# A change to a kernel

A Trainium2 kernel in raw Bass. Each change is traced through the code before it is run; then its result is given, and at the end why.

## The inputs

From the reference program:

~~~python
D_MODEL = 1024
BATCH = 1
SEQ = 512
DEPTH = 2
N_EVEN = (DEPTH + 1) // 2
N_ODD = DEPTH // 2
D_FF = 2816
POOL_WINDOWS = (2, 4, 8, 16)
POOL_GROUPS = len(POOL_WINDOWS)
POOL_DIM = D_MODEL // 2
POOL_GROUP_DIM = POOL_DIM // POOL_GROUPS
MLA_HEADS = 8
QK_NOPE_DIM = D_MODEL // 16
QK_ROPE_DIM = D_MODEL // 32
QK_HEAD_DIM = QK_NOPE_DIM + QK_ROPE_DIM
V_HEAD_DIM = D_MODEL // 16
Q_LORA_RANK = 3 * D_MODEL // 8
KV_LORA_RANK = D_MODEL // 4
ROPE_THETA = 10000.0
Q_BLOCK = 128
MIX_IN_EVEN = POOL_DIM + Q_LORA_RANK + KV_LORA_RANK + QK_ROPE_DIM
MIX_OUT_EVEN = POOL_DIM + MLA_HEADS * V_HEAD_DIM
CONV_DIM = D_MODEL
CONV_WIDTH = 3
NORM_EPS = 1e-6
DEPTH_2 = 1
MIX_WIDTH = D_MODEL
FNET_WIDTH = MIX_WIDTH // 2
FNET_GROUPS = 4
FNET_GROUP_DIM = FNET_WIDTH // FNET_GROUPS
HEAD_DIM = 64
N_Q_HEADS = (MIX_WIDTH - FNET_WIDTH) // HEAD_DIM
N_KV_HEADS = 2
GQA_GROUP = N_Q_HEADS // N_KV_HEADS
ATTN_WIDTH = N_Q_HEADS * HEAD_DIM
KV_WIDTH = N_KV_HEADS * HEAD_DIM
GRID_W = 64
def setup_inputs(seed=0):
    out = dict(first_inputs(seed))
    for name, value in second_inputs(seed + 1).items():
        if name != "x":
            out[name + "_2"] = value
    return out
def setup_inputs(seed=0):
    import zlib
    import numpy as np
    out = dict(_drawn_inputs(seed))
    spreads = {}
    factors = {'a_q_a_norm': 8.0,
     'a_kv_a_norm': 5.697,
     'a_q_head_norm': 8.0,
     'a_k_head_norm': 8.0,
     'ffn1_norm_2': 4.35,
     'mix_norm_2': 3.957,
     'fnet_b_2': 29.45,
     'q_norm_2': 8.0,
     'k_norm_2': 8.0,
     'ffn2_norm_2': 4.732}
    for name, (base, spread) in spreads.items():
        noise = np.random.default_rng([zlib.crc32(name.encode()), seed]).standard_normal(out[name].shape)
        drawn = base * np.exp(spread * noise) if base else spread * noise
        out[name] = __import__('jax').numpy.asarray(drawn.astype(out[name].dtype))
    for name, factor in factors.items():
        out[name] = (out[name] * factor).astype(out[name].dtype)
    return out
~~~

## The kernel

This version passes the check below. Parts that the changes do not touch are left out, as marked.

~~~python
from collections import namedtuple
from contextlib import ExitStack
import numpy as np
import concourse.bass as bass
from concourse import mybir
from concourse.alu_op_type import AluOpType as ALU
F = mybir.dt.float32
R = mybir.dt.float32r
ACT = mybir.ActivationFunctionType
AX = mybir.AxisListType.X
T = 512
D = 1024
KT = D // 128
# ... lines 14 to 20 left out
BLOCKED = 12
PLAIN_KS = (*range(BLOCKED), 20, 21)
# ... lines 23 to 39 left out
HERE = "here"
# ... lines 41 to 50 left out
class Waits:
    def __init__(self, e, counting):
        self.e, self.counting, self.seen = e, counting, {}
    def wait_ge(self, event, name):
        if name is HERE:
            value = event.n
        elif isinstance(name, int):
            value = name
        elif self.counting:
            value = event.value.get(name, 1)
        else:
            value = event.value[name]
        if value > self.seen.get(event, 0):
            self.seen[event] = value
            self.e.wait_ge(event.sem, value)
class Counting:
    def wait_ge(self, *a, **k):
        return self
# ... lines 69 to 74 left out
def rows_of(w, k0, k1, n0, n1):
    return w[k0:k1, n0:n1].rearrange("(k p) n -> p k n", p=min(128, k1 - k0))
def chunks(w, k0, k1, n0, n1, per=None):
# ... lines 78 to 80 left out
    for k in range(k0, k1, per * 128):
# ... lines 82 to 92 left out
def chunks_rest(wg, wu, parts):
    f = wg.shape[1]
    n = f - GROUPED
    return [([(0, (0, n), 0, rows_of(wg, k0, k1, GROUPED, f)), (0, (n, 2 * n), 0, rows_of(wu, k0, k1, GROUPED, f))],
             2 * n, (k1 - k0) // 128) for k0, k1 in parts]
def chunks_ffn(s, wg, wu, wd):
    got = chunks_rest(wg, wu, FIRST if s == 1 else REST)
    for n0 in range(0, GROUPED, 512):
        blocks = {}
        for kh in range(2):
            for name, w, k0 in (("B11", wg, 0), ("B12", wu, 0), ("B21", wg, 512), ("B22", wu, 512)):
                k = k0 + 256 * kh
                blocks[name, kh] = ([(0, (0, 512), 0, rows_of(w, k, k + 256, n0, n0 + 512))], 512, 2)
        got.append((s, n0 == 0, blocks))
    for t0, t1, per in DOWN:
        if t0 == 4:
            blocks = {}
            for kh in range(2):
                for name, k0, n0 in (("B11", 0, 0), ("B12", 0, 512), ("B21", 512, 0), ("B22", 512, 512)):
                    k = 128 * BLOCKED + k0 + 256 * kh
                    blocks[name, kh] = ([(0, (0, 512), 0, rows_of(wd, k, k + 256, n0, n0 + 512))], 512, 2)
            got.append((s, None, blocks))
        got += chunks(wd, 0, 128 * BLOCKED, 128 * t0, 128 * t1, per) + chunks(wd, GROUPED, wd.shape[0], 128 * t0, 128 * t1)
# ... lines 116 to 122 left out
def plan(stream):
# ... lines 124 to 138 left out
    for c in stream:
# ... lines 140 to 154 left out
        for name in UNITS:
            for kh in range(2):
                b11, b12, b21, b22 = (("raw", raw[b, kh]) for b in ("B11", "B12", "B21", "B22"))
                part = ("part", kh + (2 if first is None else 0))
                source, total = {
                    "t1": (b12, (b11, b12, None) if first is None or first and s in ADDED_FIRST else (b12, b11, ALU.add)), "t2": (part, (b22, b12, ALU.add)),
                    "t3": (b11, (part, b11, ALU.subtract)), "t4": (part, (b21, part, ALU.add if first and kh else None)),
# ... lines 162 to 170 left out
def weight_stream(a):
# ... lines 172 to 174 left out
    for n0, n1 in ((0, 256), (256, 512), (896, 1024), (1024, 1184), (512, 768), (768, 896)):
        got += chunks(wi, 0, D, n0, n1, 8 if n1 - n0 == 128 else 4)
# ... lines 177 to 183 left out
    for k0 in (0, 512):
        for n0 in range(256 if k0 == 0 else 0, D, 256):
            got += chunks(a["a_w_out"][0], k0, k0 + 512, n0, n0 + 256)
    for s, w, l in ((3, "ffn2", 0), (4, "ffn1", 1)):
        got += chunks_ffn(s, a[w + "_w_gate"][l], a[w + "_w_up"][l], a[w + "_w_down"][l])
    for m in range(KT):
        for part in (1, 2, 0):
            n0 = part * D + m * 128
            got += chunks(a["c_w_in"][0], 0, D, n0, n0 + 128, 8)
    got += chunks_down(a["c_w_out"][0], D)
    got += chunks_ffn(6, a["ffn2_w_gate"][1], a["ffn2_w_up"][1], a["ffn2_w_down"][1])
    got += chunks_ffn(7, a["ffn1_w_gate_2"], a["ffn1_w_up_2"], a["ffn1_w_down_2"])
    for n0, n1 in ((1024, 1280), (512, 1024), (0, 256), (256, 512)):
        got += chunks(a["w_in_2"], 0, D, n0, n1)
# ... lines 198 to 200 left out
    for k0 in (0, 512):
        for n0 in range(0, D, 256):
            got += chunks(a["w_out_2"], k0, k0 + 512, n0, n0 + 256)
    got += chunks_ffn(9, a["ffn2_w_gate_2"], a["ffn2_w_up_2"], a["ffn2_w_down_2"])
    return got
def build(nc, a, out):
    ctx = ExitStack()
    with ctx:
# ... lines 209 to 211 left out
        def sb(name, shape, dt):
# ... lines 213 to 215 left out
            return nc.alloc_sbuf_tensor_at(name, shape, dt, offset=at)
        mm, whi, act, wlo, dve, pool = (Event(sem(n)) for n in ("mm", "whi", "act", "wlo", "dve", "pool"))
# ... lines 218 to 221 left out
        turned_in = [Event(sem(f"turned_in{m}")) for m in range(6)]
        X = sb("X", [128, KT, T], F)
        Xh_at = -(-(place[0] - 128) // 256) * 256 + 128
        Xh = sb("Xh", [128, KT, T], R)
        Xl_at = -(-(place[0] - 128) // 256) * 256 + 128
        Xl = sb("Xl", [128, KT, T], R)
        raw = [sb(f"raw{i}", [128, CAP], F) for i in PLAIN]
        wh = [sb(f"wh{i}", [128, CAP], R) for i in PLAIN]
        wl = [sb(f"wl{i}", [128, CAP], R) for i in PLAIN]
# ... lines 231 to 234 left out
        identR = sb("identR", [128, 128], R)
        onesR = sb("onesR", [128, 128], R)
        maskR = sb("maskR", [128, 128], R)
# ... lines 238 to 241 left out
        sq_at = -(-(place[0] - 128) // 256) * 256 + 128
# ... lines 243 to 246 left out
        diag = sb("diag", [128, 2, T], R)
        r4h = sb("r4h", [128, 4], R)
        r4l = sb("r4l", [128, 4], R)
# ... lines 250 to 262 left out
        def at(name, shape, dt, offset):
            return nc.alloc_sbuf_tensor_at(name, shape, dt, offset=stage_at + offset)
        H = at("H", [128, 22, 4, 128], F, 0)
        Hrest = at("Hrest", [128, 4, 256], F, 20 * 2048)
        Qf = [at(f"Qf{j}", [128, 4, 256], F, 16384 + 4096 * j) for j in range(3)]
        Hl = at("Hl", [128, 22, T], R, 0)
        Sf = [at(f"Sf{j}", [128, 4, 256], F, 4096 * j) for j in range(4)]
        Sh = [at(f"Sh{j}", [128, 4, 256], R, 45056 + 8192 * j) for j in range(4)]
        Sl = [at(f"Sl{j}", [128, 4, 256], R, 49152 + 8192 * j) for j in range(4)]
        part = [at(f"part{j}", [128, CAP], F, 77824 + 4096 * j) for j in range(2)]
        part += [at("part2", [128, CAP], F, 90112), nc.alloc_sbuf_tensor_at("part3", [128, CAP], F, offset=acc_at)]
        totals = part
        Dh = [nc.alloc_sbuf_tensor_at(f"Dh{j}", [128, 4, 256], R, offset=Xh_at + 4096 * j) for j in range(4)]
        Df = [nc.alloc_sbuf_tensor_at(f"Df{j}", [128, 4, 256], F, offset=Xl_at + 4096 * j) for j in range(4)]
        Dl = [nc.alloc_sbuf_tensor_at(f"Dl{j}", [128, 4, 256], R, offset=Xl_at + 4096 * j) for j in range(4)]
        wh.append(at("wh3", [128, CAP], R, 86016))
        wl.append(at("wl3", [128, CAP], R, 90112))
        raw += [at(f"raw{i}", [128, CAP], F, 94208 + 4096 * (i - 3)) for i in range(3, N_RAW)]
        Hh0, Hh16, Hh20 = at("Hh0", [128, 16, T], R, 45056), at("Hh16", [128, 4, T], R, 77824), at("Hh20", [128, 2, T], R, 86016)
        fin = at("fin", [128, KT, T], F, 94208)
        fsq = at("fsq", [128, T], F, 94208 + 16384)
        fdiag = [b[:, 0:T // 2] for b in sq]
        U1 = nc.alloc_sbuf_tensor_at("U1", [128, 2, T], F, offset=sq_at)
        U2 = nc.alloc_sbuf_tensor_at("U2", [128, 2, T], F, offset=rb_at)
        U3 = nc.alloc_sbuf_tensor_at("U3", [128, 2, T], F, offset=diag_at)
        squares3 = at("squares3", [128, 4, 4, 128], F, 45056 + 16384)
        squares5 = at("squares5", [128, 4, 4, 128], F, 77824)
        squares4 = nc.alloc_sbuf_tensor_at("squares4", [128, 2, 4, 128], F, offset=acc_at)
        def squares(m):
            return {3: squares3, 4: squares4, 5: squares5}[m][:, :, :, :] if m > 2 else H[:, 4 * m + 8:4 * m + 12, :, :]
        def block_moves(s, m):
            spans = [slice(32 * i, 32 * i + 32) for i in range(4)]
            for j in spans:
                for i in spans:
                    if m != 4:
                        k = 4 * min(m, 4)
                        yield H[j, k:k + 4, :, i], squares(m)[i, :, :, j]
                    else:
                        whole = (FFN[s][0] - GROUPED - j.start + 127) // 128
                        yield H[j, 20:20 + whole, :, i], squares4[i, 0:whole, :, j]
        def move_of(k):
            return 4 if k >= 20 else 5 if k >= 16 else k // 4
        def Hh(k):
            return Hh0[:, k, :] if k < 16 else Hh16[:, k - 16, :] if k < 20 else Hh20[:, k - 20, :]
        def source_of(n):
# ... lines 308 to 314 left out
        aRB = sb("a_RB", [128, 10, T], R)
        aQT = [sb(f"a_QT{i}", [128, 2, T], R) for i in range(2)]
        aKT = [sb(f"a_KT{i}", [128, 2, T], R) for i in range(2)]
        aV = sb("a_V", [128, 4, 8, 2, 64], R)
# ... lines 319 to 339 left out
        Y = [sb(n, [128, KT, T], R) for n in ("c_Yh", "c_Yl")]
# ... lines 341 to 343 left out
        gRB = sb("g_RB", [128, 8, T], R)
        gKT = sb("g_KT", [128, 2, 2, T], R)
        gV = sb("g_V", [128, 4, 2, 2, 64], R)
        gABh, gABl = (sb(n, [128, 4, 4, 128], R) for n in ("g_ABh", "g_ABl"))
        gQS = sb("g_QS", [128, 8, T], R)
        gfold = [sb(f"g_fold{i}", [128, T + 2], F) for i in range(2)]
        gZ = [sb(n, [128, 4, 128], R) for n in ("g_Zh", "g_Zl")]
# ... lines 351 to 390 left out
        def turned(m, k):
# ... lines 392 to 431 left out
        def tensor_program(e, w):
# ... lines 433 to 504 left out
            def last_tile(s, half):
# ... lines 506 to 531 left out
                for part, (q0, q1) in enumerate(HALVES):
                    name = ("down", s, 7, part)
                    bank = take(LAST[part][0], name)
                    for i, k in enumerate(PLAIN_KS):
# ... lines 536 to 539 left out
                        if k == 21 and half:
                            mm2(bank[:, q0:q1], h[:, kk, :], l[:, kk, :], Hh(k)[:, q0:q1], True, name)
                        else:
                            mm3(bank[:, q0:q1], h[:, kk, :], l[:, kk, :], Hh(k)[:, q0:q1], Hl[:, k, q0:q1], k == 0, k == 21,
# ... lines 544 to 577 left out
                            names.append(("used", u))
                        mm3(into[t][:, 0:2 * n], Xh[:, k + kk, sl], Xl[:, k + kk, sl], h[:, kk, :], l[:, kk, :],
                            k + kk == 0, last, *names)
                    k += nk
                    if hooks:
                        hooks.pop(0)()
            def product(s, g, into, name, lh, ll, kh0, column, start, amid=nothing):
                for kh in range(2):
                    u, h, l, _ = chunk()
                    for kk in range(2):
                        k, end = kh0 + 2 * kh + kk, kh == 1 and kk == 1
                        for i in range(2):
                            sl = slice(column + 128 * i, column + 128 * i + 128)
                            names = [("used", u)] if kk and i else []
                            if end and i:
                                names.append((name, s, g))
                            mm3(into[:, i, :], lh[:, k, sl], ll[:, k, sl], h[:, kk, :], l[:, kk, :],
                                start and kh == 0 and kk == 0, end, *names, again=not start)
                    if kh == 0:
                        amid()
            def blocked(s):
                a, b, d, x = pairs_of(s)
                def inputs(k0, q0):
                    def parts(k):
                        w.wait_ge(act, ("hh", s, k0 + k))
                        w.wait_ge(dve, ("hl", s, k0 + k))
                        return Hh(k0 + k)[:, q0:q0 + 256], Hl[:, k0 + k, q0:q0 + 256]
                    return parts
                def sums(j):
                    def parts(k):
                        w.wait_ge(act, ("Dh", s, j))
                        w.wait_ge(dve, ("Dl", s, j))
                        return Dh[j][:, k, :], Dl[j][:, k, :]
                    return parts
                def turned_product(p, name, parts, start=True):
                    into = take_pair(p, (name, s))
                    for kh in range(2):
                        u, h, l, _ = chunk()
                        for kk in range(2):
                            rh, rl = parts(2 * kh + kk)
                            for f in range(4):
                                fresh = start and f % 2 == 0 and kh == 0 and kk == 0
                                names = [("used", u)] if kk and f == 3 else []
                                if kh and kk and f == 3:
                                    names.append((name, s))
                                sl, q = slice(128 * f, 128 * f + 128), slice(256 * (f % 2), 256 * (f % 2) + 256)
                                o, again = into[:, f // 2, q], not fresh
                                e.matmul(o, l[:, kk, sl], rh, start=fresh, stop=True, skip_group_check=again)
                                e.matmul(o, h[:, kk, sl], rl, start=False, stop=True, skip_group_check=True)
                                i = e.matmul(o, h[:, kk, sl], rh, start=False, stop=True, skip_group_check=True)
                                if names:
                                    i.then_inc(mm.up(*names), 1)
                turned_product(a, "dA", inputs(BLOCKED, 0))
                turned_product(x, "dE", sums(2))
                turned_product(b, "dB", sums(1))
                turned_product(d, "dD", sums(0))
                turned_product(b, "dB2", inputs(BLOCKED + 4, 256))
                turned_product(a, "dA2", inputs(BLOCKED + 4, 0), False)
                turned_product(x, "dE2", sums(3), False)
                mm.also(("dused", s))
            def ffn(s):
                rest(s)
                def made(j):
                    w.wait_ge(act, ("Sh", s, j))
                    w.wait_ge(dve, ("Sl", s, j))
                a, b, d, x = pairs_of(s)
                for g in range(5):
                    product(s, g, take_pair(a, ("A", s, g)), "A", Xh, Xl, 0, 0, True,
                            stats(s, stat_bank(s))[0] if g == 0 and s == 1 else nothing)
                    made(2)
                    product(s, g, take_pair(x, ("E", s, g)), "E", Sh[2], Sl[2], 0, 0, True)
                    made(1)
                    product(s, g, take_pair(b, ("B", s, g)), "B", Sh[1], Sl[1], 0, 0, True)
                    made(0)
                    product(s, g, take_pair(d, ("D", s, g)), "D", Sh[0], Sl[0], 0, 0, True)
                    product(s, g, take_pair(b, ("B2", s, g)), "B2", Xh, Xl, 4, 256, True)
                    product(s, g, take_pair(a, ("A2", s, g)), "A2", Xh, Xl, 4, 0, False)
                    made(3)
                    product(s, g, take_pair(x, ("E2", s, g)), "E2", Sh[3], Sl[3], 0, 0, False)
                mm.also(("xused", s))
# ... lines 658 to 725 left out
            def attention(m, prepare, fill):
# ... lines 727 to 744 left out
                def output(h, part):
# ... lines 746 to 751 left out
                    w.wait_ge(act, ("turned", s, 4 * h + 1 + 2 * part))
                    w.wait_ge(dve, ("turned", s, 4 * h + 1 + 2 * part))
                    for j in js:
                        q0 = max(lo, 128 * j) if m.causal else lo
# ... lines 756 to 758 left out
                        e.matmul(bank[:, q0:hi], v, m.PTl[:, j, q0:hi], start=j == 0, stop=False)
                        i = e.matmul(bank[:, q0:hi], v, m.PTh[:, j, q0:hi], start=False, stop=j == js[-1])
# ... lines 761 to 816 left out
            def mixer_mla(s):
# ... lines 818 to 826 left out
                mm.also(("xused", s))
# ... lines 828 to 840 left out
                def latents(k0, kt, t):
                    sl = slice(t * 128, t * 128 + 128)
                    for k in range(k0, k0 + kt):
                        w.wait_ge(act, ("lat", s, k))
                        w.wait_ge(dve, ("lat", s, k))
                    return [(aRB[:, k, sl], aRB[:, 5 + k, sl]) for k in range(k0, k0 + kt)]
# ... lines 847 to 894 left out
            def mixer_conv(s):
# ... lines 896 to 900 left out
                mm.also(("xused", s))
# ... lines 902 to 905 left out
            def mixer_fnet(s):
                hooks = [nothing, *stats(s, 3, 4)]
                ready = x_ready(s)
                for blk, width in enumerate((256, 512)):
                    into = [4 * (1 - blk) + t for t in range(4)]
                    k0 = 0
                    while k0 < KT:
                        n, h, l, nk = chunk()
                        for t in range(4):
                            sl = slice(t * 128, t * 128 + 128)
                            if k0 == 0:
                                into[t] = take(into[t], ("tok", s, blk, t))
                            for k in range(nk):
                                kk = k0 + k
# ... lines 920 to 924 left out
                        k0 += nk
# ... lines 926 to 929 left out
                mm.also(("xused", s))
# ... lines 931 to 998 left out
        def scalar_program(e, w):
# ... lines 1000 to 1016 left out
            def use(chunks=1):
                for _ in range(chunks):
                    used[0] += 1
                    while split[0] < len(units) and split[0] - units[split[0]].ahead < used[0]:
                        high()
# ... lines 1022 to 1039 left out
            def copy(dst, src, *names, scale=1.0):
                e.activation(dst, src, ACT.Copy, scale=scale).then_inc(act.up(*names), 1)
# ... lines 1042 to 1053 left out
            def residual(s, kt, gain):
                for t0, t1, per in DOWN if s < 9 else DOWN[0:-1]:
                    if t0 > 0 or s == 5:
                        use(-(-kt // per))
                    for t in range(t0, t1):
                        if gain:
                            x_high(s, t, gain, "xused", s)
# ... lines 1061 to 1067 left out
            def hidden_high(s, k):
                rows = last_block(s) if k == 21 else 128
                w.wait_ge(mm, (("D", "B", "E", "E2", "E2", "E2")[k // 4], s, 4))
                w.wait_ge(turned_in[move_of(k)], ("turned", s, move_of(k)))
                if k == 8:
                    w.wait_ge(turned_in[3], ("turned", s, 3))
                copy(Hh(k)[0:rows, :], H[0:rows, k, :, :].rearrange("p t q -> p (t q)"), ("hh", s, k))
# ... lines 1075 to 1086 left out
            def ffn(s):
# ... lines 1088 to 1110 left out
                for g in range(5):
                    for u in range(14):
# ... lines 1113 to 1121 left out
                        if u == 2 and g == 0:
                            w.wait_ge(dve, ("S3", s))
                            copy(Sh[0][:, :, :], Sf[0][:, :, :], ("Sh", s, 0))
                        if u == 3:
                            w.wait_ge(mm, ("A", s, g))
                            w.wait_ge(dve, ("gated", s, g))
                            copy(U2[:, :, :], pairs[pairs_of(s)[0]][:, :, :], ("U1", s, g), ("read", ("A", s, g)))
                        if u == 5 and g == 0:
                            w.wait_ge(dve, ("S4", s))
                            copy(Sh[3][:, :, :], Sf[3][:, :, :], ("Sh", s, 3))
                        if u == 10:
                            silu_late(s, g)
                        if u in (10, 11, 12) and g == 4:
                            for k in PLAIN_KS[2 * u - 20:2 * u - 18]:
                                hidden_high(s, k)
                if s == 1:
                    constants()
                for p in range(14):
                    if p in (0, 4, 8, 12):
# ... lines 1141 to 1159 stand in the diff
                        w.wait_ge(mm, ("dA", s))
                        copy(U2[:, :, :], pairs[pairs_of(s)[0]][:, :, :], ("dU1", s), ("read", ("dA", s)))
                for t in range(4):
                    use()
                    output(s, t, gain)
                for t0, t1, _ in DOWN[2:] if s < 9 else DOWN[2:-1]:
                    if t0 > 4:
                        use(3)
                    for t in range(t0, t1):
                        output(s, t, gain)
            def attention(m, prepare, fill):
                s = m.s
                def exponentials(k):
                    n, P = m.cols(k), m.P[k % len(m.P)]
                    w.wait_ge(dve, ("nb", s, k))
                    if k >= len(m.P):
                        w.wait_ge(mm, ("turn", s, k - len(m.P)))
                    elif not m.causal:
# ... lines 1178 to 1188 left out
                def turned_high(k):
                    w.wait_ge(mm, ("turn", s, k))
                    w.wait_ge(mm, ("out", s, k // 4 - 1, k % 4 // 2) if k >= 4 else ("ahead", s))
                    copy(turned(m, k)[0], banks[bank_of["turn", s, k]][:, 0:m.cols(k)].rearrange("p (c q) -> p c q", q=128),
                         ("turned", s, k))
                def put(h):
                    rows, g = m.q_rows(h), 4 + h // 2
                    w.wait_ge(mm, ("out", s, h, 1))
                    w.wait_ge(mm, ("xused", s))
# ... lines 1198 to 1233 left out
            def mixer_mla(s):
# ... lines 1235 to 1267 left out
                w.wait_ge(act, HERE)
                e.activation(akrs[:, :, :], akrm[:, :, :], ACT.Square).then_inc(act.up(("krs", s)), 1)
                use()
                w.wait_ge(mm, ("xused", s))
# ... lines 1272 to 1333 left out
            def mixer_fnet(s):
# ... lines 1335 to 1384 left out
                w.wait_ge(mm, ("xused", s))
# ... lines 1386 to 1423 left out
            for part, (q0, q1) in enumerate(HALVES):
                w.wait_ge(dve, ("x", 9, 7, part))
                e.activation(fsq[:, q0:q1], X[:, 7, q0:q1], ACT.Square).then_inc(act.up(("fsq", part)), 1)
# ... lines 1427 to 1431 left out
        def vector_program(e, w):
# ... lines 1433 to 1437 left out
            def add(n):
# ... lines 1439 to 1444 left out
                w.wait_ge(dve, HERE)
                e.tensor_tensor(half_of(units[n].source), half_of(a), half_of(b), op).then_inc(dve.up(("t", n)), 1)
            def low():
# ... lines 1448 to 1456 left out
                e.tensor_tensor(part_of(n, wl), source_of(n), part_of(n, wh).bitcast(F), ALU.subtract).then_inc(
# ... lines 1458 to 1460 left out
            def use(chunks=1):
                for _ in range(chunks):
                    used[0] += 1
                    while split[0] < len(units) and split[0] - units[split[0]].ahead < used[0]:
                        low()
            def tt(dst, a, b, op, *names):
                e.tensor_tensor(dst, a, b, op).then_inc(dve.up(*names), 1)
# ... lines 1468 to 1474 left out
            def add_square(dst, *names):
# ... lines 1476 to 1478 left out
                w.wait_ge(dve, HERE)
# ... lines 1480 to 1486 left out
            def x_low(s, t, gain, *free):
# ... lines 1488 to 1490 left out
                stt(Xl[:, t, :], X[:, t, :], col(gain, t), Xh[:, t, :].bitcast(F), ALU.mult, ALU.subtract, ("xl", s, t))
# ... lines 1492 to 1500 left out
            def norm(s, b=6):
                variance(small[s % 2], b, D, ("stat", s), ("var", s))
# ... lines 1503 to 1505 left out
                for i, part in enumerate((r4h, r4l)):
                    w.wait_ge(dve, HERE)
                    tt(diag[:, i, :].rearrange("p (t q) -> p t q", t=4), bc(ident, 1, [128, 4, 128]),
                       bc(part[:, :].bitcast(F), 2, [128, 4, 128]), ALU.mult, ("diag", s))
                    if i == 0:
                        tt(r4l[:, :], r4[s % 2][:, :], r4h[:, :].bitcast(F), ALU.subtract)
# ... lines 1512 to 1520 left out
            def residual(s, tile_bank, kt, factor, gain):
                for t0, t1, per in DOWN if s < 9 else DOWN[0:-1]:
                    if t0 > 0 or s == 5:
                        use(-(-kt // per))
                    for t in range(t0, t1):
# ... lines 1526 to 1528 left out
                        if gain:
                            x_low(s, t, gain, "xused", s)
                        x_square(s, t)
            def hidden_low(s, k):
                rows = last_block(s) if k == 21 else 128
                dst = Hl[:, k, :] if rows == 128 else Hh(k)[rows:2 * rows, :]
                w.wait_ge(act, ("hh", s, k))
                tt(dst, H[0:rows, k, :, :].rearrange("p t q -> p (t q)"), Hh(k)[0:rows, :].bitcast(F), ALU.subtract,
                   ("hl", s, k))
            def turn_squares(s, m, *ks):
# ... lines 1539 to 1541 left out
                for k in ks:
                    e.transpose(squares(m)[:, k, :, :], H[:, 4 * min(m, 4) + k, :, :]).then_inc(dve.up(("squares", s, m)), 1)
# ... lines 1544 to 1548 left out
            def gate(s, g, first):
                for i in range(2):
                    t = first + i
                    h = H[:, 4 * g:4 * g + 4, t, :]
# ... lines 1553 to 1563 left out
            def last_sum(s, g):
                x = pairs[pairs_of(s)[3]]
                w.wait_ge(mm, ("E2", s, g))
                tt(hidden(g, 0), blocks(x), blocks(U2), ALU.subtract, ("C12", s, g), ("read", ("E2", s, g)))
            def hidden(g, first):
                return H[:, 4 * g:4 * g + 4, first:first + 2, :].rearrange("p k t f -> p t k f")
            def blocks(ap):
                return ap[:, :, :].rearrange("p t (k f) -> p t k f", k=4)
            def ffn(s):
# ... lines 1573 to 1580 left out
                tt(Sf[2][:, :, :], Qf[1][:, :, :], Sf[2][:, :, :], ALU.subtract, ("S1", s))
                use()
                w.wait_ge(act, ("Sh", s, 2))
                tt(Sl[2][:, :, :], Sf[2][:, :, :], Sh[2][:, :, :].bitcast(F), ALU.subtract, ("Sl", s, 2))
                w.wait_ge(dve, ("S1", s))
                w.wait_ge(act, ("first half", s))
                tt(Sf[1][:, :, :], Qf[0][:, :, :], Sf[2][:, :, :], ALU.subtract, ("N2", s))
                for t in late_squares(s):
                    x_square(s - 1, t)
                if s not in SUMMED_LATE:
                    variance(small[s % 2], stat_bank(s), D, ("stat", s), ("var", s))
                use()
                w.wait_ge(act, ("Sh", s, 1))
                tt(Sl[1][:, :, :], Sf[1][:, :, :], Sh[1][:, :, :].bitcast(F), ALU.subtract, ("Sl", s, 1))
                use()
                if s in SUMMED_LATE:
                    variance(small[s % 2], stat_bank(s), D, ("stat", s), ("var", s))
                a, b, d, x = (pairs[p] for p in pairs_of(s))
                for g in range(5):
                    for u in range(14):
                        if u == 1 and g > 0:
                            gate(s, g - 1, 0)
                        if u == (5 if g == 0 else 6):
                            w.wait_ge(act, ("U1", s, g))
                            w.wait_ge(mm, ("B", s, g))
                            tt(U2[:, :, :], U2[:, :, :], b[:, :, :], ALU.subtract, ("U2", s, g), ("read", ("B", s, g)))
                        if u == 8:
                            w.wait_ge(mm, ("D", s, g))
                            w.wait_ge(dve, ("U2", s, g))
                            tt(U3[:, :, :], d[:, :, :], U2[:, :, :], ALU.add, ("U3", s, g), ("read", ("D", s, g)))
                            w.wait_ge(mm, ("E", s, g))
                            w.wait_ge(dve, ("U3", s, g))
                            for m in {2: (0,), 3: (1,), 4: (2,)}.get(g, ()):
                                w.wait_ge(turned_in[m], ("turned", s, m))
                            tt(hidden(g, 2), blocks(x), blocks(U3), ALU.subtract, ("C22", s, g), ("read", ("E", s, g)))
# ... lines 1616 to 1623 left out
                        if u == 1 and g == 0:
                            tt(Sf[0][:, :, :], Qf[0][:, :, :], Qf[1][:, :, :], ALU.subtract, ("S3", s))
                        if u == 2 and g == 0:
                            w.wait_ge(act, ("Sh", s, 0))
                            tt(Sl[0][:, :, :], Sf[0][:, :, :], Sh[0][:, :, :].bitcast(F), ALU.subtract, ("Sl", s, 0))
                        if u == 3 and g == 0:
                            w.wait_ge(act, ("other half", s))
                            w.wait_ge(dve, ("N2", s))
                            tt(Sf[3][:, :, :], Qf[2][:, :, :], Sf[1][:, :, :], ALU.subtract, ("S4", s))
                        if u == 5 and g == 0:
                            w.wait_ge(act, ("Sh", s, 3))
                            tt(Sl[3][:, :, :], Sf[3][:, :, :], Sh[3][:, :, :].bitcast(F), ALU.subtract, ("Sl", s, 3))
                        if u in (2, 3) and 0 < g < 4:
                            turn_squares(s, g - 1, 2 * u - 4, 2 * u - 3)
                        if u in (4, 5) and g == 4:
                            turn_squares(s, 3, 2 * u - 8, 2 * u - 7)
                        if u == 0 and g == 1:
                            turn_rest_squares(s, f - GROUPED)
                        if u == 11:
                            gate(s, g, 2)
# ... lines 1644 to 1649 stand in the diff
                        gate(s, 4, 0)
                    if p in (0, 4, 8, 12):
                        use()
                    for k in PLAIN_KS[CONVERTED[p]:CONVERTED[p + 1]]:
# ... lines 1654 to 1667 stand in the diff
                        ("read", ("down", s, t)))
                def output(t):
                    if gain:
                        x_low(s, t, gain, "dused", s)
                    x_square(s, t)
                def onto(f0, q0, source, factor, *names):
# ... lines 1674 to 1703 stand in the diff
                        tt(U2[:, :, :], U2[:, :, :], b[:, :, :], ALU.subtract, ("dU2", s), ("read", ("dB", s)))
                    if u == 8:
                        w.wait_ge(mm, ("dD", s))
                        w.wait_ge(dve, ("dU2", s))
                        tt(U3[:, :, :], d[:, :, :], U2[:, :, :], ALU.add, ("dU3", s), ("read", ("dD", s)))
                        w.wait_ge(mm, ("dE", s))
                        onto(4, 256, x, 0.5, ("read", ("dE", s)))
                    if u == 9:
                        onto(4, 256, U3, -0.5)
                        onto(0, 256, U3, 0.5)
                    if u == 10:
                        w.wait_ge(mm, ("dB2", s))
                        onto(0, 256, b, 0.5, ("read", ("dB2", s)))
                    if u == 11:
                        onto(4, 0, U2, -0.5)
                    use()
                w.wait_ge(mm, ("dA2", s))
                onto(0, 0, a, 0.5, ("read", ("dA2", s)), *(("x", s, t) for t in range(4)))
# ... lines 1722 to 1732 left out
            def attention(m, prepare, fill, scales):
# ... lines 1734 to 1738 left out
                def bias(k):
                    scales(k)
                    w.wait_ge(dve, HERE)
                    ts(m.nb[:, k:k + 1], m.mx[:, k:k + 1], asc[:, k % 4, k // 4:k // 4 + 1], None, ALU.mult, None, ("nb", s, k))
                def turned_low(k):
                    dh, dl = turned(m, k)
                    w.wait_ge(act, ("turned", s, k))
                    tt(dl, banks[bank_of["turn", s, k]][:, 0:m.cols(k)].rearrange("p (c q) -> p c q", q=128), dh.bitcast(F),
                       ALU.subtract, ("turned", s, k), ("read", ("turn", s, k)))
                def put(h):
# ... lines 1749 to 1751 left out
                    tt(low, bank[0:64, :], Xh[rows, g, :].bitcast(F), ALU.subtract)
                    w.wait_ge(dve, HERE)
# ... lines 1754 to 1800 left out
            def mixer_mla(s):
# ... lines 1802 to 1820 left out
                def pooling():
                    for g in range(4):
                        u, ends = ups[g], [aT1, aT2]
                        src = u
                        for k in range(g + 1):
# ... lines 1826 to 1828 left out
                            w.wait_ge(dve, HERE)
# ... lines 1830 to 1833 left out
                        w.wait_ge(dve, HERE)
                        tt(dst[:, 16:32], src[:, 16:32], col("inv", 16 * g, 16), ALU.mult)
                        w.wait_ge(dve, HERE)
                        tt(dst[:, 16:32], dst[:, 16:32], u[:, 16:32], ALU.subtract)
                        stt(dst[:, 32:528], src[:, 32:528], 1.0 / (2 << g), u[:, 32:528], ALU.mult, ALU.subtract,
# ... lines 1839 to 1843 left out
                        tt(buf[:, 1, :], dst[:, 16:528], buf[:, 0, :].bitcast(F), ALU.subtract, ("pooled", s, g))
# ... lines 1845 to 1849 left out
                def latent(n, b):
# ... lines 1851 to 1858 left out
                    w.wait_ge(dve, HERE)
                    stt(aRB[:, 5 + n, :], z[:, :], g, aRB[:, n, :].bitcast(F), ALU.mult, ALU.subtract, ("lat", s, n))
# ... lines 1861 to 1898 left out
                for g in range(4):
                    w.wait_ge(act, ("ch", s, g))
                    stt(Xl[:, g, :], banks[g][:, :], col("pscale", g), Xh[:, g, :].bitcast(F), ALU.mult, ALU.subtract,
# ... lines 1902 to 1908 left out
                for c in range(2):
                    use()
                    hs = slice(4 * c, 4 * c + 4)
                    for t in range(4):
# ... lines 1913 to 1915 left out
                        stt(aV[:, t, hs, 1, :], v4[:, :, 64:128], ar4[1][:, t:t + 1], aV[:, t, hs, 0, :].bitcast(F), ALU.mult,
                            ALU.subtract, ("v", s, t), ("read", ("kv", s, c, t)))
                    w.wait_ge(dve, HERE)
                    tt(avk[:, :, hs], assk[:, :, hs], bc(assr[:, :], 2, [128, 4, 4]), ALU.add)
                    w.wait_ge(dve, HERE)
# ... lines 1921 to 1929 left out
                def queries(g):
                    h0, nh = QGROUPS[g]
                    hs = slice(h0, h0 + nh)
                    for t in range(4):
# ... lines 1934 to 1939 left out
                        if t == 3:
                            w.wait_ge(dve, HERE)
                            tt(avq[:, :, hs], assq[:, :, hs], bc(ar2q[:, :], 2, [128, 4, nh]), ALU.mult)
                            w.wait_ge(dve, HERE)
# ... lines 1944 to 1959 left out
                def prepare(k):
# ... lines 1961 to 1965 left out
                    if which == 0:
                        tt(buf[0:96, 1, :], bank[0:96, :], buf[0:96, 0, :].bitcast(F), ALU.subtract, ("q", s, h),
                           ("read", ("qt", s, h)))
                    else:
                        stt(buf[0:96, 1, :], bank[0:96, :], agcol[0:96, 0:1], buf[0:96, 0, :].bitcast(F), ALU.mult,
                            ALU.subtract, ("k", s, h), ("read", ("kt", s, h)))
# ... lines 1972 to 1978 left out
            def mixer_conv(s):
                begin(s)
                r = rb[s % 2][:, :]
                for m in range(KT):
# ... lines 1983 to 1997 left out
                    w.wait_ge(dve, HERE)
                    tt(u[:, 2:], u[:, 2:], h[:, :], ALU.mult)
                    w.wait_ge(dve, HERE)
                    ts(y[:, :], u[:, 0:T], c0, None, ALU.mult, None)
                    w.wait_ge(dve, HERE)
                    stt(y[:, :], u[:, 1:T + 1], c1, y[:, :], ALU.mult, ALU.add)
                    w.wait_ge(dve, HERE)
# ... lines 2005 to 2007 left out
                    w.wait_ge(dve, HERE)
                    tt(y[:, :], g[:, :], y[:, :], ALU.mult, ("y", s, m))
                    w.wait_ge(act, ("yh", s, m))
                    w.wait_ge(dve, HERE)
                    tt(Y[1][:, m, :], y[:, :], Y[0][:, m, :].bitcast(F), ALU.subtract, ("yl", s, m))
                residual(s, lambda t: (6 + t) % 8 if t < 6 else t - 2, KT, 1.0, "ffn2_1")
            def mixer_fnet(s):
# ... lines 2015 to 2037 left out
                for blk in range(2):
                    if blk:
                        use(4)
                    for t in range(4):
                        bank, product = banks[4 * (1 - blk) + t], ("tok", s, blk, t)
                        if blk == 0:
# ... lines 2044 to 2046 left out
                            stt(gV[:, t, :, 1, :], v2, r1[:, t:t + 1], gV[:, t, :, 0, :].bitcast(F), ALU.mult, ALU.subtract,
# ... lines 2048 to 2058 left out
                    if blk == 0:
                        w.wait_ge(dve, HERE)
# ... lines 2061 to 2064 left out
                w.wait_ge(dve, HERE)
                tt(gvq[:, :, :], gssq[:, :, :], bc(gr2[:, :], 2, [128, 4, 8]), ALU.mult)
                w.wait_ge(dve, HERE)
                ts(gvq[:, :, :], gvq[:, :, :], 1.0 / 64, EPS, ALU.mult, ALU.add, ("vq", s))
                ts(gr8[:, :], r1[:, :], 0.125, None, ALU.mult, None)
                def minus(dst, src, hi, act_name, product, *names):
                    w.wait_ge(act, act_name)
                    tt(dst, src, hi.bitcast(F), ALU.subtract, ("read", product), *names)
                w.wait_ge(act, ("rb", s))
                def fold(g):
# ... lines 2075 to 2082 left out
                    w.wait_ge(dve, HERE)
                    tt(half[:, 0:256], Z[:, 0:256], Z[:, 512:256:-1], ALU.add)
                    tt(half[:, 256:512], Z[:, 0:256], Z[:, 512:256:-1], ALU.subtract, ("fold", s, g))
                def folded_low(g):
# ... lines 2087 to 2089 left out
                    tt(gRB[:, 4 + g, :], gP[g][:, :], gRB[:, g, :].bitcast(F), ALU.subtract)
                    tt(gZ[1][:, g, 0:1], gfold[g % 2][:, 256:257], gZ[0][:, g, 0:1].bitcast(F), ALU.subtract, ("u", s, g))
# ... lines 2092 to 2132 left out
                def mixed_low(g):
                    w.wait_ge(act, ("ch", s, g))
                    stt(Xl[:, g, :], banks[bank_of["mixed", s, g]][:, :], col("fb", g), Xh[:, g, :].bitcast(F), ALU.add,
                        ALU.subtract, ("cl", s, g), ("read", ("mixed", s, g)))
# ... lines 2137 to 2155 left out
            for t in range(KT):
                w.wait_ge(x_in[t], 16)
                w.wait_ge(act, ("xh", 0, t))
                stt(Xl[:, t, :], X[:, t, :], gain0[:, t:t + 1], Xh[:, t, :].bitcast(F), ALU.mult, ALU.subtract,
# ... lines 2160 to 2171 left out
            def last_norm(part):
                w.wait_ge(mm, ("stat", 10, part))
                ts(small[part][:, 0:2], banks[LAST[part][1]][:, 0:2], 1.0 / D, EPS, ALU.mult, ALU.add, ("var", 10, part))
# ... lines 2175 to 2192 left out
        def gpsimd_program(e, w):
# ... lines 2194 to 2196 left out
            def tt(dst, a, b, op, *names):
                e.tensor_tensor(dst, a, b, op).then_inc(pool.up(*names), 1)
# ... lines 2199 to 2299 left out
            def mixer_fnet(s):
# ... lines 2301 to 2313 left out
                for blk in range(2):
# ... lines 2315 to 2320 left out
                    if blk == 0:
                        inverse_root(grk[:, :, :], gvk[:, :, :], [4, 2], ("rk", s), ("vk", s))
                        w.wait_ge(dve, ("rk", s))
                        w.wait_ge(pool, HERE)
# ... lines 2325 to 2342 left out
        def sync_program(e, w):
            for event in (*raw_in, *x_in, *turned_in, par_in, gain_in, out_in):
                event.n = 0
            def fetch(n):
                moves, width, nk, r, before = loads[n]
                if isinstance(before, int):
                    w.wait_ge(whi, ("w", release[before]))
                    w.wait_ge(wlo, ("w", release[before]))
                elif before:
                    for event in (mm, act, dve, pool) if before[0] == "end" else (mm,):
                        w.wait_ge(event, before)
                for row, (c0, c1), k0, src in moves:
                    dst = raw[r][row:row + src.shape[0], 0:nk * width].rearrange("p (k n) -> p k n", n=width)
                    e.dma_start(dst[:, k0:k0 + src.shape[1], c0:c1], src).then_inc(raw_in[r].sem, 16)
                    raw_in[r].n += 16
                raw_in[r].also(("w", n))
            def moves(s, m):
                w.wait_ge(dve, ("squares", s, m))
                for dst, src in block_moves(s, m):
                    e.dma_start(dst, src).then_inc(turned_in[m].sem, 16)
                    turned_in[m].n += 16
                    turned_in[m].also(("turned", s, m))
                    yield
            moves_before = {}
# ... lines 2367 to 2373 stand in the diff
                        moves_before.setdefault(at_load, []).append((batch, count))
            def load_x(t):
                e.dma_start(X[:, t, :], a["xT"][t * 128:(t + 1) * 128, :]).then_inc(x_in[t].sem, 16)
            e.dma_start(gain0[:, :], a["par"][:, 0:KT]).then_inc(gain_in.sem, 16)
            load_x(0)
            fetch(0)
            load_x(1)
            fetch(1)
            for t in (2, 3):
                load_x(t)
            fetch(2)
            for t in (4, 5):
                load_x(t)
            fetch(3)
            for t in (6, 7):
                load_x(t)
            for n in range(4, 13):
                fetch(n)
            e.dma_start(par[:, :], a["par"]).then_inc(par_in.sem, 16)
# ... lines 2393 to 2397 left out
            for part, (q0, q1) in enumerate(HALVES):
                for t in ((0, 2, 4, 6), (2, 0, 4, 6))[part]:
                    w.wait_ge(pool if t == 0 and part == 1 else dve, ("fin", t + 1, part))
                    e.dma_start(out[t * 128:(t + 2) * 128, q0:q1].rearrange("(k p) n -> p k n", p=128),
                                fin[:, t:t + 2, q0:q1]).then_inc(out_in.sem, 16)
# ... lines 2403 to 2452 left out
def kernel(**inputs):
    import concourse.bacc as _bacc
    from concourse.bass_utils import run_bass_kernel_spmd as _run
    x = {k: np.asarray(v) for k, v in inputs.items()}
# ... lines 2457 to 2487 left out
    out = nc.dram_tensor("out_0", (D, T), F, kind="ExternalOutput").ap()
# ... lines 2489 to 2491 left out
~~~

## The check

Each version is built for the chip and then run in the instruction-level simulator with its race detector on. The run must end, and the outputs must be finite and agree with the reference within bounds. A version can fail by a data race, a semaphore race, a deadlock, NaN or inf, wrong values, a read of memory that it has not written, or a refusal by the build. The simulator fills memory that was never written with NaN and refuses most reads of bytes that still belong to an earlier tile.

## Change 1, to the kernel above

~~~diff
--- before.py
+++ after.py
@@ -1141,19 +1141,22 @@
                         use()
                     for k in PLAIN_KS[CONVERTED[p]:CONVERTED[p + 1]]:
                         hidden_high(s, k)
+                    if p == 8:
+                        for k in range(BLOCKED, BLOCKED + 4):
+                            hidden_high(s, k)
+                w.wait_ge(dve, ("D", s, 0))
+                copy(Dh[0][:, :, :], Df[0][:, :, :], ("Dh", s, 0))
                 w.wait_ge(dve, ("h", s, 4))
                 use()
                 for j in (2, 1):
                     w.wait_ge(dve, ("D", s, j))
                     copy(Dh[j][:, :, :], Df[j][:, :, :], ("Dh", s, j))
                 use()
-                for j in (0, 3):
-                    w.wait_ge(dve, ("D", s, j))
-                    copy(Dh[j][:, :, :], Df[j][:, :, :], ("Dh", s, j))
-                for k0 in (BLOCKED, BLOCKED + 4):
-                    use()
-                    for k in range(k0, k0 + 4):
-                        hidden_high(s, k)
+                w.wait_ge(dve, ("D", s, 3))
+                copy(Dh[3][:, :, :], Df[3][:, :, :], ("Dh", s, 3))
+                use(2)
+                for k in range(BLOCKED + 4, BLOCKED + 8):
+                    hidden_high(s, k)
                 for u in range(14):
                     use()
                     if u == 3:
@@ -1644,6 +1647,14 @@
                         if u in (11, 12, 13) and g == 4:
                             for k in PLAIN_KS[2 * u - 22:2 * u - 20]:
                                 hidden_low(s, k)
+                def inputs(k0, q0):
+                    return H[:, k0:k0 + 4, :, :].rearrange("p k t q -> p k (t q)")[:, :, q0:q0 + 256]
+                def difference(j, x, y):
+                    w.wait_ge(dve, HERE)
+                    tt(Df[j][:, :, :], x, y, ALU.subtract, ("D", s, j))
+                def difference_low(j):
+                    w.wait_ge(act, ("Dh", s, j))
+                    tt(Dl[j][:, :, :], Df[j][:, :, :], Dh[j][:, :, :].bitcast(F), ALU.subtract, ("Dl", s, j))
                 for p in range(14):
                     if p == 0:
                         last_sum(s, 4)
@@ -1654,14 +1665,14 @@
                         hidden_low(s, k)
                     if p < 2:
                         turn_squares(s, 5, 2 * p, 2 * p + 1)
-                def inputs(k0, q0):
-                    return H[:, k0:k0 + 4, :, :].rearrange("p k t q -> p k (t q)")[:, :, q0:q0 + 256]
-                def difference(j, x, y):
-                    w.wait_ge(dve, HERE)
-                    tt(Df[j][:, :, :], x, y, ALU.subtract, ("D", s, j))
-                def difference_low(j):
-                    w.wait_ge(act, ("Dh", s, j))
-                    tt(Dl[j][:, :, :], Df[j][:, :, :], Dh[j][:, :, :].bitcast(F), ALU.subtract, ("Dl", s, j))
+                    if p in (9, 10):
+                        for k in (2 * p - 18, 2 * p - 17):
+                            hidden_low(s, BLOCKED + k)
+                    if p == 11:
+                        w.wait_ge(turned_in[3], ("turned", s, 3))
+                        w.wait_ge(mm, ("xused", s))
+                        difference(0, inputs(BLOCKED, 0), inputs(BLOCKED, 256))
+                difference_low(0)
                 def add_down(t):
                     w.wait_ge(mm, ("down", s, t))
                     stt(X[:, t, :], banks[down_bank(s, t)][:, :], 0.5, X[:, t, :], ALU.mult, ALU.add, ("x", s, t),
@@ -1674,30 +1685,26 @@
                     view = X[:, f0:f0 + 4, q0:q0 + 256]
                     w.wait_ge(dve, HERE)
                     stt(view, source[:, :, :].rearrange("p b (f q) -> p (b f) q", f=2), factor, view, ALU.mult, ALU.add, *names)
-                for m in (3, 5):
-                    w.wait_ge(turned_in[m], ("turned", s, m))
-                w.wait_ge(mm, ("xused", s))
+                w.wait_ge(turned_in[5], ("turned", s, 5))
                 difference(2, inputs(BLOCKED, 256), inputs(BLOCKED + 4, 256))
                 difference(1, inputs(BLOCKED, 0), Df[2][:, :, :])
                 for t in range(2):
                     add_down(t)
                 use()
-                difference(0, inputs(BLOCKED, 0), inputs(BLOCKED, 256))
                 difference(3, inputs(BLOCKED + 4, 0), Df[1][:, :, :])
                 use()
-                for j, k0 in ((2, BLOCKED), (1, BLOCKED + 2)):
-                    difference_low(j)
-                    for k in (k0, k0 + 1):
-                        hidden_low(s, k)
-                use()
-                for j, k0 in ((0, BLOCKED + 4), (3, BLOCKED + 6)):
-                    difference_low(j)
-                    for k in (k0, k0 + 1):
-                        hidden_low(s, k)
+                difference_low(2)
+                difference_low(1)
+                use()
                 use()
                 for t in range(2, 4):
                     add_down(t)
                 for u in range(14):
+                    if u in (4, 5):
+                        for k in (2 * u - 8, 2 * u - 7):
+                            hidden_low(s, BLOCKED + 4 + k)
+                    if u == 7:
+                        difference_low(3)
                     if u == 6:
                         w.wait_ge(act, ("dU1", s))
                         w.wait_ge(mm, ("dB", s))
@@ -2367,7 +2374,7 @@
             for s in FFN:
                 for m, places in ((0, ((1, 4, 8), (1, 8, 8))), (4, ((1, 2, 8), (2, 2, 8))), (1, ((2, 4, 8), (2, 8, 8))),
                                   (2, ((3, 4, 8), (3, 8, 8))),
-                                  (3, ((4, 0, 6), (4, 2, 2), (4, 3, 2), (4, 4, 4), (4, 5, 2))), (5, ((4, 6, 6), (4, 7, 10)))):
+                                  (3, ((4, 0, 6), (4, 2, 2), (4, 3, 2), (4, 4, 4), (4, 5, 2))), (5, ((4, 6, 4), (4, 7, 2), *((4, n, 2) for n in range(8, 13))))):
                     batch = moves(s, m)
                     for g, n, count in places:
                         at_load = group_loads[s][g + 1] + n if g < 4 else group_loads[s][4] + 8 + n
~~~

### Trace

1. Hunks in the diff's order.
   - ACT, `ffn`, 1141: at p == 8, `hidden_high` for k 12..15 (reads H, writes Hh0[12..15]). After the p loop, the Dh[0] copy. Then Dh[2], Dh[1], Dh[3], `use(2)`, and `hidden_high` 16..19.
   - DVE, 1644: `inputs`, `difference` and `difference_low` are defined before the p loop. No operand changes.
   - DVE, 1654: `hidden_low` 12..15 at p = 9, 10. `difference(0, ...)` at p = 11, with waits on turned_in[3] and `xused`. `difference_low(0)` after the loop.
   - DVE, 1674: only turned 5 is waited for. Then differences 2, 1, 3 and lows 2, 1. `hidden_low` 16..19 moves to u = 4, 5 and `difference_low(3)` to u = 7.
   - SP, 2367: move 5 is spread over more load places.

2. ACT at p == 8. `hidden_high(s, 12)` has k//4 = 3, so it waits for `("E2", s, 4)`, and `move_of(12)` = 12 // 4 = 3, so it waits for turned 3. Hh0 starts at stage byte 45056, so its rows 12..15 are 45056 + 24576 = 69632 up to 77824. Those bytes held Sh[3] (69632..73728) and Sl[3] (73728..77824). Their last reader is product E2, and the wait on E2 of group 4 covers it. squares3 covers 61440..69632 and does not touch them. The source H[12..15] is filled by move 3, whose completion is waited for. This placement closes.

3. Dh[0] on ACT waits for `("D", s, 0)`. DVE increments that at p = 11, after `w.wait_ge(mm, ("xused", s))`, so both Df[0] over Xl and Dh[0] over Xh follow the PE's last use of X. `difference_low(0)` then waits for `("Dh", s, 0)`. ACT reaches that copy after its p == 12 `use()`, and DVE has done its own p == 12 `use()` before its wait. No cycle is seen between the two. The other lows also wait on their own Dh event.

4. DVE at p = 9 and 10: `for k in (2 * p - 18, 2 * p - 17)` gives 0, 1 and then 2, 3, so `hidden_low` runs on k = 12, 13, 14, 15. It waits `w.wait_ge(act, ("hh", s, k))`, which ACT gives at its p == 8. The ACT read of H is therefore finished before DVE writes. But where does it write? `dst = Hl[:, k, :]` for rows == 128.
   - `H = at("H", [128, 22, 4, 128], F, 0)`: row k is 4 * 128 * 4 = 2048 bytes at 2048k.
   - `Hl = at("Hl", [128, 22, T], R, 0)`: row k is 512 * 4 = 2048 bytes at 2048k.
   - Hence Hl[12] and H[12] are the same bytes 24576..26624, and rows 12..15 are 24576..32768. The low part replaces the full value in place.

5. Does anything still need the full H[12..15]? At p = 11: `difference(0, inputs(BLOCKED, 0), inputs(BLOCKED, 256))`, and `inputs(k0, q0)` returns `H[:, k0:k0 + 4, ...]`, so it reads H[12..15] for both operands. After the loop, `difference(2, inputs(BLOCKED, 256), inputs(BLOCKED + 4, 256))` and `difference(1, inputs(BLOCKED, 0), Df[2])` read the same rows again. In the removed code, all four differences preceded every `hidden_low` of rows 12..19. The new order puts rows 12..15 first. No line between p = 10 and p = 11 writes H[12..15] back: move 3 has already completed, because `hidden_high(12)` waited for it.

6. Is this a race or a wrong value? `difference` begins with `w.wait_ge(dve, HERE)`, and the preceding `hidden_low` calls increment dve through `tt`. The Trainium skill says a same-engine read-after-write on the Vector engine needs a semaphore; this wait is that semaphore. The accesses are ordered, so each difference reliably reads the low parts. Nothing is unwritten and nothing is non-finite.

7. Size of the error. Hh holds the float32r copy and Hl the remainder, so Hl is a small rounding residue. Df[0] becomes a difference of two residues instead of B11 - B12. Df[2] becomes residue - H[16..19] instead of a difference of two full blocks. Df[1] is residue - Df[2], and Df[3] = H[16..19] - Df[1] inherits it. These feed `sums(0..3)`: products dD, dB, dE and dE2. dA still uses the right Hh and Hl. The recombination through U2, U3 and `onto` relies on exact cancellation between those products, so whole terms of the blocked down projection (k 12..19, features 4..7 and more) go missing or stay uncancelled. This happens in every ffn stage, and the result is added to X with factor 0.5.

8. Rows 16..19 for comparison: `hidden_low(s, BLOCKED + 4 + k)` at u = 4, 5 gives k = 0..3, after `difference(2)` and `difference(3)` have read H[16..19]. That order is sound. `difference_low(2)` and `difference_low(1)` overwrite Df in place after `difference(1)` and `difference(3)` have read Df[2] and Df[1]. `difference_low(3)` at u = 7 precedes the dE2 product's need, and the dB2 product's wait for hl 16..19 is met at u = 4, 5, before DVE's own wait for dB2 at u = 10.

9. `use` counts between the p loop and the u loop: DVE has 1 + 1 + 1 + 1 = 4. ACT has 1 + 1 + 2 = 4, where it formerly had 4 as well. They agree.

10. SP: move 5 has 4 x 4 = 16 steps; 4 + 2 + 5 * 2 = 16, so the batch is fully issued. The last steps now come at load place 12 instead of 7. DVE's wait on turned 5 then depends on SP reaching that load, whose `release` entry comes from `plan`. Those lines are left out, so whether SP stalls there cannot be formed. No cycle is shown by the printed lines.

11. Operands: `difference(0)` and the moved copies keep their previous shapes, engines and SBUF placement, so no new operand kind appears for the build to refuse.

12. Weighing. Step 5 holds on every schedule: rows 12..15 of H are overwritten by their low parts before three differences read them, with every access ordered and finite. The unseen load schedule of step 10 is only a possibility. The forecast is finite but wrong outputs.

Verdict before the run: it gives wrong values (chance of passing: 3 in 100).

### Result

The version read memory that it had not written, or went out of bounds.

~~~text
RuntimeError: Attempt to read data for sbuf tensor H_83 (id: 40) accessed memory that's potentially conflicting with
  - Hl_88 (line 264, 
~~~

## Trying a fix

Steps 4 and 5 found this fault. In the message, H_83 is the tensor being read and Hl_88, at line 264, the conflicting one: `Hl[12..15]` took over the bytes of `H[12..15]`. The message is cut after "line 264,". The four low writes must follow the differences; after `difference_low(1)` they still precede `add_down(2)` and `dA`'s consumers.

~~~diff
--- before.py
+++ after.py
@@ -1666,7 +1666,4 @@
                     if p < 2:
                         turn_squares(s, 5, 2 * p, 2 * p + 1)
-                    if p in (9, 10):
-                        for k in (2 * p - 18, 2 * p - 17):
-                            hidden_low(s, BLOCKED + k)
                     if p == 11:
                         w.wait_ge(turned_in[3], ("turned", s, 3))
@@ -1696,4 +1693,6 @@
                 difference_low(2)
                 difference_low(1)
+                for k in range(BLOCKED, BLOCKED + 4):
+                    hidden_low(s, k)
                 use()
                 use()
~~~

Differences 0, 2 and 1 now read the full rows 12 to 15 before `hidden_low` replaces them, and the self-wait of `difference(3)` orders the last read before the write. The `use` counts stay equal. The PE gets `hl` 12 to 15 before the vector engine waits for `dB`. The remaining risk is move 5, spread up to load place 12: the release of those loads rests on left-out lines and could deadlock, though a pass is likelier. Chance of passing: 72 in 100.

The patched version passed the check.

The pass confirms that moving the four low writes behind the reads cures the fault; the patched version was not run on a chip. "must follow the differences" is too strong: `difference(3, ...)` reads no row of 12 to 15, and low parts stored off H's bytes need no such order. Given up: these rows' low parts, and so `dA`, again come after the wait for move 5.

## Why change 1 failed

The deciding rule is the check's own: it refuses most reads of bytes that now belong to another tile, whether or not they hold finite data. In the kernel before the change, all four differences came before any `hidden_low` of rows 12 to 19, and that protected these rows.

A chip would be harmed (not run): `wait_ge(dve, HERE)` orders the overwrite before the read, so by the code the differences take residues and the down projection is wrong.

The trace in hindsight. Steps 4 and 5 reached the cause. In step 6, "Nothing is unwritten and nothing is non-finite" is true, but it does not ask whose bytes are read. Step 12 went wrong when it made of this a forecast of finite but wrong outputs. The check as printed "refuses most reads of bytes that still belong to an earlier tile", and two names on the same bytes had already been shown, with the low part written last and the full row read next. That names the outcome: the run stops at the read, before any output is compared.

Step 7's size of error describes what a chip would compute (not run), not what the simulator reports. It also misnames an operand: "B11 - B12" are names of weight blocks in `chunks_ffn`, while Df[0] is the difference of columns 0 to 255 and 256 to 511 of H rows 12 to 15. The counts in steps 9 and 10 hold. Step 10 raised the load schedule only as a possibility; the patched version leaves that line as the change made it and passes.

To carry over. When a change moves a write earlier, or a read later, and the written name shares bytes with the name that is read, list every later read through the old name that comes before those bytes are written again through it; if one remains and is ordered behind the write, expect this simulator, which refuses most such reads, to stop there before any value is compared.
